# A change to a kernel

A Trainium2 kernel in raw Bass. Each change is traced through the code before it is run; then its result is given, and at the end why.

## The inputs

From the reference program:

~~~python
D_MODEL = 1024
BATCH = 1
SEQ = 512
DEPTH = 2
GRID_W = 64
CTX_LEN = 256
HEAD_DIM = 64
NA_HEADS = 4
NA_WIN_R = 8
NA_WIN_C = 16
ML_HEADS = 4
ML_CONV = 3
ML_CHUNK = 128
MLA_HEADS = 8
MLA_NOPE = 64
MLA_ROPE = 32
MLA_V = 64
Q_LORA = 384
KV_LORA = 256
NA_W = NA_HEADS * HEAD_DIM
ML_W = ML_HEADS * HEAD_DIM
MLA_W = MLA_HEADS * MLA_V
D_MIX = NA_W + ML_W + MLA_W
D_FF = -(-8 * D_MODEL // (3 * 256)) * 256
ROPE_BASE = 10000.0
EPS = 1e-6
Q_BLOCK = 128
NA_SCALE = HEAD_DIM ** -0.5
MLA_SCALE = (MLA_NOPE + MLA_ROPE) ** -0.5
IN_SPLITS = (NA_W, NA_W, NA_W, ML_W, ML_W, ML_W, ML_W, 4 * ML_HEADS, Q_LORA, KV_LORA, MLA_ROPE)
IN_OFFSETS = tuple(sum(IN_SPLITS[:i + 1]) for i in range(len(IN_SPLITS) - 1))
D_IN = sum(IN_SPLITS)
kernel_name = 'hybrid_na_mlstm_mla_dit_block'
_drawn_inputs = setup_inputs
def setup_inputs(seed: int = 0) -> dict:
    key = jax.random.key(seed)
    ks = jax.random.split(key, 24)
    D = D_MODEL
    def nrm(k, shape, s):
        return jax.random.normal(k, shape, jnp.float32) * s
    lin = jnp.linspace(3.0, 6.0, ML_HEADS, dtype=jnp.float32)
    zer = jnp.zeros((ML_HEADS,), jnp.float32)
    gate_base = jnp.concatenate([zer, lin, zer, lin])[None, :]
    return {
        'x': nrm(ks[0], (BATCH, SEQ, D), 1.0),
        'c': nrm(ks[1], (BATCH, D), 1.0),
        'ctx': nrm(ks[2], (BATCH, CTX_LEN, D), 1.0),
        'c_ctx': nrm(ks[3], (D,), 1.0),
        'w_mod': nrm(ks[4], (DEPTH, D, 6 * D), 0.5 * D ** -0.5),
        'b_mod': nrm(ks[5], (DEPTH, 6 * D), 0.02),
        'g_mix': 1.0 + nrm(ks[6], (DEPTH, D), 0.05),
        'g_ffn': 1.0 + nrm(ks[7], (DEPTH, D), 0.05),
        'w_in': nrm(ks[8], (DEPTH, D, D_IN), D ** -0.5),
        'b_gate': gate_base + nrm(ks[9], (DEPTH, 4 * ML_HEADS), 0.1),
        'na_qk_gain': 1.0 + nrm(ks[10], (DEPTH, 2, HEAD_DIM), 0.05),
        'na_rpb': nrm(ks[11], (DEPTH, NA_HEADS, 2 * NA_WIN_R - 1, 2 * NA_WIN_C - 1), 0.2),
        'ml_conv_w': nrm(ks[12], (DEPTH, ML_CONV, 2 * ML_W), ML_CONV ** -0.5),
        'ml_conv_b': nrm(ks[13], (DEPTH, 2 * ML_W), 0.02),
        'ml_head_gain': 1.0 + nrm(ks[14], (DEPTH, ML_HEADS, HEAD_DIM), 0.05),
        'mla_gq': 1.0 + nrm(ks[15], (DEPTH, Q_LORA), 0.05),
        'mla_gkv': 1.0 + nrm(ks[16], (DEPTH, KV_LORA), 0.05),
        'w_uq': nrm(ks[17], (DEPTH, Q_LORA, MLA_HEADS * (MLA_NOPE + MLA_ROPE)), Q_LORA ** -0.5),
        'w_ukv': nrm(ks[18], (DEPTH, KV_LORA, MLA_HEADS * (MLA_NOPE + MLA_V)), KV_LORA ** -0.5),
        'mla_qk_gain': 1.0 + nrm(ks[19], (DEPTH, 2, MLA_NOPE + MLA_ROPE), 0.05),
        'w_out': nrm(ks[20], (DEPTH, D_MIX, D), D_MIX ** -0.5),
        'w_ffn_in': nrm(ks[21], (DEPTH, D, 2 * D_FF), D ** -0.5),
        'w_ffn_out': nrm(ks[22], (DEPTH, D_FF, D), D_FF ** -0.5),
    }
def setup_inputs(seed=0):
    import zlib
    import numpy as np
    out = dict(_drawn_inputs(seed))
    spreads = {}
    factors = {'g_mix': 6.633,
     'na_qk_gain': 8.0,
     'na_rpb': 8.0,
     'ml_conv_b': 36.826,
     'ml_head_gain': 8.0,
     'mla_gq': 8.0,
     'mla_gkv': 8.0,
     'mla_qk_gain': 8.0}
    for name, (base, spread) in spreads.items():
        noise = np.random.default_rng([zlib.crc32(name.encode()), seed]).standard_normal(out[name].shape)
        drawn = base * np.exp(spread * noise) if base else spread * noise
        out[name] = __import__('jax').numpy.asarray(drawn.astype(out[name].dtype))
    for name, factor in factors.items():
        out[name] = (out[name] * factor).astype(out[name].dtype)
    return out
~~~

## The kernel

This version passes the check below. Parts that the changes do not touch are left out, as marked.

~~~python
import concourse.bass as bass
from concourse import mybir
from contextlib import ExitStack
import numpy as np
D_MODEL, SEQ, CTX_LEN, DEPTH = 1024, 512, 256, 2
TOK = CTX_LEN + SEQ
GRID_W, HEAD_DIM = 64, 64
NA_HEADS, NA_WIN_R, NA_WIN_C = 4, 8, 16
ML_HEADS, ML_CHUNK = 4, 128
MLA_HEADS, NOPE, ROPE, V_DIM = 8, 64, 32, 64
QK_DIM = NOPE + ROPE
Q_LORA, KV_LORA = 384, 256
# ... lines 13 to 15 left out
P = 128
KT = D_MODEL // P
TT = TOK // P
CT = CTX_LEN // P
NG = 4 * ML_HEADS
NDR = 2 * NA_WIN_R - 1
NDC = 2 * NA_WIN_C - 1
NEG = -1.0e30
# ... lines 24 to 30 stand in the diff
FF_IN, FF_OUT = [], []
_u = FF0
for _n in FF_GROUPS:
    FF_IN.append(_u)
    FF_OUT.append(_u + 2 * _n)
    _u += 2 * _n + KT
UNITS = _u
RAW = 4
MODU = 12
MODC = 2 * MODU
# ... lines 41 to 47 stand in the diff
C_CONV = 70
C_HG = 86
C_CQ, C_CKV = 88, 91
C_MQ, C_MK = 93, 94
# ... lines 52 to 56 left out
def build(nc, x_t, c_t, w_mod, w_stream, cols, rpb, c_f32, c_rope, c_gate, c_dir, out):
    fp32, fp32r, bf16 = mybir.dt.float32, mybir.dt.float32r, mybir.dt.bfloat16
    ALU, ACT, AX = mybir.AluOpType, mybir.ActivationFunctionType, mybir.AxisListType
    es = ExitStack()
    with es:
        def sb(name, shape, dt=fp32, stack=es):
            return stack.enter_context(nc.sbuf_tensor(name, shape, dt))
        def sem(name):
            return es.enter_context(nc.semaphore(name))
        xres = sb("xres", [P, KT, TOK])
        hhi = sb("hhi", [P, KT, TOK], fp32r)
        hlo = sb("hlo", [P, KT, TOK], fp32r)
# ... lines 69 to 72 left out
        ident = consts[:, 0:P]
        ones = consts[:, P:2 * P]
        ones2 = consts[:, 2 * P:3 * P]
        band = consts[:, 3 * P:3 * P + 256]
# ... lines 77 to 82 stand in the diff
        amix = sb("amix", [P, DEPTH, 2, KT, 2])
        cin = sb("cin", [P, KT, 2])
        csil = sb("csil", [P, KT, 32])
        eps = sb("eps", [P, 1])
        stat = sb("stat", [P, 2, 8])
        psum = es.enter_context(nc.psum_tensor("psum", [P, 8 * 512], fp32))
        def bank(n):
            return psum[:, 512 * n:512 * n + 512]
# ... lines 91 to 126 left out
        def ma_scope(a):
            d = dict(cqhi=a("cqhi", [P, 3, TOK], fp32r), cqlo=a("cqlo", [P, 3, TOK], fp32r),
                     ckhi=a("ckhi", [P, 2, TOK], fp32r), cklo=a("cklo", [P, 2, TOK], fp32r),
                     kr=a("krraw", [P, TOK]), sqk=a("masqk", [P, TOK]), sqq=a("masqq", [P, TOK]),
# ... lines 131 to 137 stand in the diff
                     rec=a("marec", [P, TOK]), of=a("maof", [P, TOK]))
            return d
        def ff_scope(a):
            return dict(uhi=a("uhi", [P, 8, TOK], fp32r), ulo=a("ulo", [P, 8, TOK], fp32r),
                        sa=a("ffsa", [P, 2, TOK]), uf=a("ffuf", [P, 2, TOK]))
        RNG, NRM, NA, ML, MA, FF = (scope(f) for f in (ring_scope, norm_scope, na_scope, ml_scope, ma_scope, ff_scope))
        mrow = RNG["row"]
        dirm = mrow[:, 0:2 * P]
        xin = [sem(f"xin{k}") for k in range(KT)]
# ... lines 147 to 152 left out
        w_used = sem("w_used")
# ... lines 154 to 165 left out
        out_done = sem("out_done")
        sq2, rs2 = sem("head_squares"), sem("head_rsqrt")
        bias_ps, bias_ev, o_ps = sem("bias_ps"), sem("bias_ev"), sem("o_ps")
        ml_t, ml_a, ml_d = sem("ml_tensor"), sem("ml_scalar"), sem("ml_vector")
        ma_t, ma_a, ma_d = sem("ma_tensor"), sem("ma_scalar"), sem("ma_vector")
        bank_full = [sem(f"bank_full{i}") for i in range(4)]
        bank_free = [sem(f"bank_free{i}") for i in range(4)]
        k_proj, q_proj, k_sq, q_sq = sem("k_projected"), sem("q_projected"), sem("k_squares"), sem("q_squares")
        k_r, q_r, k_t, q_t = sem("k_rsqrt"), sem("q_rsqrt"), sem("k_scaled"), sem("q_scaled")
# ... lines 175 to 180 stand in the diff
            for g, n in enumerate(FF_GROUPS):
                if j < at + n:
                    return FF_IN[g] - FF0 + 2 * (j - at)
# ... lines 184 to 188 left out
        def u0(l, off):
            return l * UNITS + off
# ... lines 191 to 194 left out
        def ranges(full):
            return [(CTX_LEN, TOK), (0, CTX_LEN)] if full else [(CTX_LEN, TOK)]
# ... lines 197 to 241 left out
        def lat_x(l, h, i):
            return TT * (MLA_HEADS * l + h) + i + 1
        def lat_back(l, h, i, n):
            at = lat_steps(l) * h + i - n
            return (at // lat_steps(l), at % lat_steps(l)) if at >= 0 else None
        def ring_order():
            order = []
            for l in range(DEPTH):
                full, n = l < DEPTH - 1, lat_steps(l)
                for h in range(-2, MLA_HEADS + 1):
                    now, nxt, nxt2 = 0 <= h < MLA_HEADS, 0 <= h + 1 < MLA_HEADS, 0 <= h + 2 < MLA_HEADS
# ... lines 253 to 282 stand in the diff
        Q_PS = psum[:, 512 * 3:512 * 3 + TOK]
        AV_BANK = 7
        XQ, CQ = slice(0, SEQ), slice(SEQ, TOK)
        def o_rows(h):
            return slice(64 * (h % 2), 64 * (h % 2) + 64), slice(64 - 64 * (h % 2), 128 - 64 * (h % 2))
# ... lines 288 to 290 left out
        def v_pairs(x):
            return x[:, 2:8, :].rearrange("p k t -> p (k t)").rearrange("p (j t n) -> p j t n", j=MLA_HEADS // 2, t=TT)
# ... lines 293 to 365 left out
        def _(act):
            A = nc.scalar.activation
            chain, hi_next, nph, smalls = [0], [0], [0], [0]
            def seq(ins):
                chain[0] += 1
                ins.then_inc(act_chain, 1)
                act.wait_ge(act_chain, chain[0])
# ... lines 373 to 378 left out
            def his(upto):
                while hi_next[0] < min(upto, DEPTH * UNITS):
                    hi(hi_next[0], hi_next[0], first=hi_next[0] < 2)
                    hi_next[0] += 1
            def barrier(next_unit):
                his(next_unit + 2)
                nph[0] += 1
                act.drain().then_inc(act_phase, 1)
                act.wait_ge(pe_phase, nph[0])
                act.wait_ge(dve_phase, nph[0])
# ... lines 389 to 571 left out
            def latent_act(l, full):
                n, scale = lat_steps(l), QK_DIM ** -0.5
                G = lambda h: MLA_HEADS * l + h
                qw = TOK if full else SEQ
                rk, rq = MA["r"][:, 0, :], MA["r"][:, 1, :]
                def filled(*name):
                    at = RINGS[(l,) + name]
                    act.wait_ge(bank_full[at % 4], at // 4 + 1)
                    return bank(RING_BANKS[at % 4]), at % 4
                def probs(h, i):
# ... lines 582 to 586 left out
                    back = lat_back(l, h, i, 3)
# ... lines 588 to 593 left out
                    A(MA["phi"][:, s % 3, :], src, ACT.Exp, scale=scale).then_inc(bank_free[b], 1)
                def v_hi(t):
                    src, b = filled("v", t)
                    v = src.rearrange("p (j a n) -> p j a n", j=MLA_HEADS // 2, a=2)
                    A(v_heads(hhi, t, 0), v[:, :, 0, :], ACT.Copy)
                    A(v_heads(hhi, t, 1), v[:, :, 1, :], ACT.Copy).then_inc(ma_v, 1)
                def k_square(h):
# ... lines 601 to 607 stand in the diff
                        act.wait_ge(k_lo, G(h))
                    for x, (c0, c1) in enumerate(((CTX_LEN, TOK), (0, CTX_LEN))):
                        src, b = filled("sumk", h, x)
                        A(rk[:, c0:c1], src[:, 0:c1 - c0], ACT.Ln, bias=eps[:, 0:1], scale=1.0 / QK_DIM).then_inc(bank_free[b], 1)
                    act.wait_ge(bank_free[b], RINGS[l, "sumk", h, 1] // 4 + 1)
                    A(rk, rk, ACT.Exp, scale=-0.5).then_inc(k_r, 1)
                def q_rsqrt(h):
                    if G(h):
                        act.wait_ge(q_lo, G(h))
                    for x, cs in enumerate((XQ, CQ) if full else (XQ,)):
                        src, b = filled("sumq", h, x)
                        A(rq[:, cs], src[:, 0:cs.stop - cs.start], ACT.Ln, bias=eps[:, 0:1],
                          scale=1.0 / QK_DIM).then_inc(bank_free[b], 1)
                    act.wait_ge(bank_free[b], RINGS[l, "sumq", h, 1 if full else 0] // 4 + 1)
                    A(rq[:, 0:qw], rq[:, 0:qw], ACT.Exp, scale=-0.5).then_inc(q_r, 1)
                def k_round(h):
                    act.wait_ge(k_t, G(h) + 1)
                    A(MA["khi"][0:96, h % 2, :], rk[0:96, :], ACT.Copy).then_inc(k_hi, 1)
                def q_round(h):
                    act.wait_ge(q_t, G(h) + 1)
                    A(MA["qhi"][0:96, h % 2, 0:qw], rq[0:96, 0:qw], ACT.Copy).then_inc(q_hi, 1)
# ... lines 629 to 688 stand in the diff
                                row(h + 1, 1)
            def ff_act(l, full):
                q0 = 0 if full else CTX_LEN
# ... lines 692 to 711 left out
            for l in range(DEPTH):
# ... lines 713 to 715 left out
                barrier(u0(l, NA_QK))
                for pr in range(2):
                    na_pair(l, pr, full)
                    barrier(u0(l, NA_QK) + 2 * pr + 2)
                    att_act(NA, l, "na", (2 * pr, 2 * pr + 1), 1.0)
                    barrier(u0(l, NA_QK) + 2 * pr + 2)
                his(u0(l, ML_G))
                barrier(u0(l, ML_G))
                ml_act(l, full)
# ... lines 725 to 731 stand in the diff
                his(u0(l, FF0) + 2)
                ff_act(l, full)
                barrier(u0(l + 1, 0))
        @block.tensor
        def _(pe):
            mm = nc.tensor.matmul
            nph, nfill = [0], [0]
            def barrier():
                nph[0] += 1
                pe.drain().then_inc(pe_phase, 1)
                pe.wait_ge(act_phase, nph[0])
                pe.wait_ge(dve_phase, nph[0])
            def mm3(dst, ah, al, bh, bl, first, last):
                mm(dst, ah, bh, start=first, stop=False)
                mm(dst, ah, bl, start=False, stop=False)
                return mm(dst, al, bh, start=False, stop=last)
            def unit(u):
                pe.wait_ge(lo_done, u + 1)
                return whi[:, u % 2, :], wlo[:, u % 2, :]
            def feature_unit(u, pair, rr, srch=None, srcl=None, m=P, nk=KT, at=0, done=True, tiles=None, last=None):
                srch, srcl = (hhi, hlo) if srch is None else (srch, srcl)
                wh, wl = whi[:, u % 2, :], wlo[:, u % 2, :]
# ... lines 754 to 875 left out
                def inverse(h, s, b, blk, qt, nk):
                    pe.wait_ge(s_rs, s + 1)
                    if b >= 2:
                        pe.wait_ge(o_lo, b - 1)
                    mm(bank(6 + b % 2)[:, 256 + P * qt:256 + P * qt + P], ones, S["dg"][:, s % 2, :],
                       start=True, stop=True).then_inc(inv_ps, 1)
# ... lines 882 to 1048 left out
            def latent_pe(l, full):
                n = lat_steps(l)
                G = lambda h: MLA_HEADS * l + h
# ... lines 1052 to 1058 left out
                def scores(h, i):
# ... lines 1060 to 1070 left out
                    else:
                        at = RINGS[l, "row", h, 1]
                        pe.wait_ge(bank_free[at % 4], at // 4 + 1)
                        for k in range(CT):
                            ks = slice(P * k, P * k + P)
                            ins = mm3(dst[:, CTX_LEN * k:CTX_LEN * k + CTX_LEN], kh[:, ks], kl[:, ks],
                                      qh[:, CQ], ql[:, CQ], True, True)
                    ins.then_inc(bank_full[b], 1)
                def values(h, i):
# ... lines 1080 to 1087 stand in the diff
                        dst, b = fill("avc", h)
                        for k in range(CT):
                            cs = slice(CTX_LEN * k, CTX_LEN * k + CTX_LEN)
                            ins = mm3(dst[:, 0:CTX_LEN], v_ones(hhi, h, k), v_ones(hlo, h, k), MA["phi"][:, s % 3, cs],
                                      MA["plo"][:, s % 3, cs], k == 0, k == CT - 1)
                        ins.then_inc(bank_full[b], 1)
                def v_tile(t):
                    wh, wl = unit(u0(l, MA_V))
                    dst, b = fill("v", t)
                    for k in range(2):
                        ts, c = slice(P * t, P * t + P), slice(512 * k, 512 * k + 512)
                        mm(dst, MA["ckhi"][:, k, ts], wh[:, c], start=k == 0, stop=False)
# ... lines 1100 to 1119 stand in the diff
                        cs = XQ if r0 else CQ
                        if r0 == 0:
                            pe.wait_ge(k_sq, G(h) + 1)
                        for k in range(3):
# ... lines 1124 to 1132 stand in the diff
                        dst, b = fill("sumk", h, x)
                        mm(dst[:, 0:r1 - r0], ones[0:96, :], MA["sqk"][0:96, r0:r1], start=True, stop=True).then_inc(bank_full[b], 1)
                def q_sums(h):
                    pe.wait_ge(q_sq, G(h) + 1)
                    for x, cs in enumerate((XQ, CQ) if full else (XQ,)):
                        dst, b = fill("sumq", h, x)
                        mm(dst[:, 0:cs.stop - cs.start], ones[0:96, :], MA["sqq"][0:96, cs], start=True, stop=True)\
                            .then_inc(bank_full[b], 1)
                def max_scores(h, t):
                    dst, b = fill("max", h, t)
                    mm(dst, MA["qhi"][0:96, h % 2, P * t:P * t + P], MA["khi"][0:96, h % 2, CTX_LEN:TOK],
                       start=True, stop=True).then_inc(bank_full[b], 1)
                def max_context(h, pair):
                    if pair == 0:
                        pe.wait_ge(k_hi, G(h) + 1)
                        pe.wait_ge(q_hi, G(h) + 1)
                    dst, b = fill("ctx", h, pair)
                    for x in range(2):
                        t = 2 * pair + x
                        ins = mm(dst[:, CTX_LEN * x:CTX_LEN * x + CTX_LEN], MA["qhi"][0:96, h % 2, P * t:P * t + P],
                                 MA["khi"][0:96, h % 2, 0:CTX_LEN], start=True, stop=True)
# ... lines 1154 to 1196 stand in the diff
            def ff_in_unit(u, par, ab, full, tiles=None):
                wh, wl = unit(u)
                dst = ff_psum(par, ab, full)
# ... lines 1200 to 1268 left out
        def _(dve):
            V = nc.vector
            chain, nph, taken = [0], [0], [0]
            def seq(ins):
                chain[0] += 1
                ins.then_inc(dve_chain, 1)
                dve.wait_ge(dve_chain, chain[0])
            def barrier():
                nph[0] += 1
                dve.drain().then_inc(dve_phase, 1)
                dve.wait_ge(pe_phase, nph[0])
                dve.wait_ge(act_phase, nph[0])
# ... lines 1281 to 1602 left out
            def latent_dve(l, full):
                n = lat_steps(l)
                G = lambda h: MLA_HEADS * l + h
                qw = TOK if full else SEQ
                rk, rq, mx = MA["r"][:, 0, :], MA["r"][:, 1, :], MA["mx"]
                def filled(*name):
                    at = RINGS[(l,) + name]
                    dve.wait_ge(bank_full[at % 4], at // 4 + 1)
                    return bank(RING_BANKS[at % 4]), at % 4
                def probs_lo(h, i):
                    s = lat_step(l, h, i)
                    at = RINGS[l, "st", h, i]
                    dve.wait_ge(bank_free[at % 4], at // 4 + 1)
                    V.tensor_tensor(MA["plo"][:, s % 3, :], MA["p"][:, s % 2, :], MA["phi"][:, s % 3, :],
                                    ALU.subtract).then_inc(p_lo, 1)
                def v_lo(t):
                    at = RINGS[l, "v", t]
                    dve.wait_ge(ma_v, TT * l + t + 1)
                    v = bank(RING_BANKS[at % 4]).rearrange("p (j a n) -> p j a n", j=MLA_HEADS // 2, a=2)
                    V.tensor_tensor(v_heads(hlo, t, 0), v[:, :, 0, :], v_heads(hhi, t, 0), ALU.subtract)
                    V.tensor_tensor(v_heads(hlo, t, 1), v[:, :, 1, :], v_heads(hhi, t, 1), ALU.subtract).then_inc(bank_free[at % 4], 1)
                def k_scale(h):
                    dve.wait_ge(k_r, G(h) + 1)
                    V.scalar_tensor_tensor(rk[0:64, :], K_PS[0:64, :], lc[0:64, l, C_MK:C_MK + 1], rk[0:64, :], ALU.mult, ALU.mult)
                    V.tensor_tensor(rk[64:96, :], MA["kr"][64:96, :], rk[64:96, :], ALU.mult).then_inc(k_t, 1)
                def q_scale(h):
                    dve.wait_ge(q_r, G(h) + 1)
                    seq(V.scalar_tensor_tensor(rq[:, 0:qw], Q_PS[:, 0:qw], lc[:, l, C_MQ:C_MQ + 1], rq[:, 0:qw], ALU.mult, ALU.mult))
                    rotate(rq[:, XQ]).then_inc(q_t, 1)
                def k_rest(h):
                    dve.wait_ge(k_hi, G(h) + 1)
                    V.tensor_tensor(MA["klo"][0:96, h % 2, :], rk[0:96, :], MA["khi"][0:96, h % 2, :], ALU.subtract).then_inc(k_lo, 1)
                def q_rest(h):
# ... lines 1636 to 1714 stand in the diff
                for g, n in enumerate(FF_GROUPS):
                    b, bo = u0(l, FF_IN[g]), u0(l, FF_OUT[g])
                    gj, gx = l * HG + j0, l * XPL + (3 + g) * KT
                    for j in range(j0, j0 + n):
                        uf, hi_, lo_ = FF["uf"][:, j % 2, q0:], FF["uhi"][:, j - j0, q0:], FF["ulo"][:, j - j0, q0:]
                        dve.wait_ge(ff_sa, l * HG + j + 1)
                        V.tensor_tensor(uf, FF["sa"][:, j % 2, q0:], ff_psum(j % 2, 1, full), ALU.mult).then_inc(ff_uf, 1)
# ... lines 1722 to 1736 left out
                    mod_mix(1, 1)
            V.memset(csil[:, :, :], 0.0).then_inc(csil_zero, 1)
            V.memset(eps[:, :], EPS).then_inc(ff_free, 2)
# ... lines 1740 to 1745 stand in the diff
            for l in range(DEPTH):
                full = l < DEPTH - 1
                norm_phase(l, 0, True)
                seq(V.drain())
                na_inputs(l)
                barrier()
                for pr in range(2):
                    na_pair(l, pr, full)
                    barrier()
# ... lines 1755 to 1770 left out
def weight_units(w_in, w_uq, w_ukv, w_out, w_ffn_in, w_ffn_out):
# ... lines 1772 to 1779 left out
    for l in range(DEPTH):
        def put(u, *parts):
            flat = np.concatenate([x.reshape(P, -1) for x in parts], axis=1)
            s[l, u, :, :flat.shape[1]] = flat
# ... lines 1784 to 1795 left out
        for at, n in ((0, 0), (64, 1), (32, 2), (96, 3)):
# ... lines 1797 to 1807 left out
        put(MA_KR, r)
        uq = rows(w_uq[l]).reshape(P, Q_LORA // P, MLA_HEADS, QK_DIM)
        uq = np.concatenate([uq, uq[..., NOPE + h2:], uq[..., NOPE:NOPE + h2]], axis=-1)
# ... lines 1811 to 1817 stand in the diff
            put(ML_OUT + j, wo[:, 2:4, 4 * j:4 * j + 4].transpose(0, 2, 1, 3))
        for j in range(4):
            put(MA_OUT + j, wo[:, 4:8, 2 * j:2 * j + 2].transpose(0, 2, 1, 3))
# ... lines 1821 to 1916 left out
def kernel(**inputs):
# ... lines 1918 to 1921 left out
    aps = [nc.dram_tensor(k, v.shape, mybir.dt.from_np(v.dtype), kind="ExternalInput").ap() for k, v in arrays.items()]
    aps.append(nc.dram_tensor("out", (P, KT, SEQ), mybir.dt.float32, kind="ExternalOutput").ap())
# ... lines 1924 to 1927 left out
~~~

## The check

Each version is built for the chip and then run in the instruction-level simulator with its race detector on. The run must end, and the outputs must be finite and agree with the reference within bounds. A version can fail by a data race, a semaphore race, a deadlock, NaN or inf, wrong values, a read of memory that it has not written, or a refusal by the build. The simulator fills memory that was never written with NaN and refuses most reads of bytes that still belong to an earlier tile.

## Change 1, to the kernel above

~~~diff
--- before.py
+++ after.py
@@ -24,7 +24,8 @@
 UW = 1024
 NA_V, NA_QK, NA_OUT = 0, 2, 6
 ML_G, ML_QK, ML_O, ML_V, ML_OUT = 8, 9, 13, 15, 17
-MA_CQ, MA_KR, MA_CKV, MA_V, MA_HEAD, MA_OUT = 19, 22, 23, 25, 26, 30
+MA_CQ, MA_KR, MA_CKV, MA_V, MA_OUT = 19, 22, 23, 26, 30
+MA_HEAD = (25, 27, 28, 29)
 FF0 = 34
 FF_GROUPS = (8, 8, 6)
 assert sum(FF_GROUPS) * P == D_FF
@@ -41,7 +42,7 @@
 MOD_HEAD = 8
 MOD_GATE = 12
 RING = 3
-RING_AT = 21344
+RING_AT = 21216
 C_GMIX, C_GFFN, C_BMOD = 0, 8, 16
 C_NAQ, C_NAK = 64, 66
 C_GI, C_GF, C_GM = 67, 68, 69
@@ -77,6 +78,7 @@
         colmask = consts[:, 3 * P + 256:3 * P + 320]
         msel = consts[:, 3 * P + 320:3 * P + 322]
         identb = sb("identb", [P, P], bf16)
+        identr = sb("identr", [P, P], fp32r)
         dirmask = sb("dirmask", [P, 2, P], bf16)
         lc = sb("lc", [P, DEPTH, NCOL])
         mods = sb("mods", [P, DEPTH, 48, 2])
@@ -131,7 +133,7 @@
                      r=a("mar", [P, 2, TOK]), tab=a("marope", [P, SEQ]), rt=a("mart", [P, SEQ]),
                      qhi=a("maqhi", [P, 2, TOK], fp32r), qlo=a("maqlo", [P, 2, TOK], fp32r),
                      khi=a("makhi", [P, 2, TOK], fp32r), klo=a("maklo", [P, 2, TOK], fp32r),
-                     mx=a("mamax", [P, 16]))
+                     mx=a("mamax", [P, 8]), mn=a("maneg", [P, 8], fp32r))
             with ExitStack() as s:
                 d.update(t=sb("mat", [P, TOK], fp32, s))
             d.update(p=a("map", [P, 2, 512]), phi=a("maphi", [P, 3, 512], fp32r), plo=a("maplo", [P, 3, 512], fp32r),
@@ -175,6 +177,7 @@
         k_hi, q_hi, k_lo, q_lo = sem("k_hi"), sem("q_hi"), sem("k_lo"), sem("q_lo")
         p_lo, av_x, col_max = sem("p_lo"), sem("values_x"), sem("col_max")
         o_rec, o_mul, o_hi, ma_v = sem("o_inverse"), sem("o_scaled"), sem("o_hi"), sem("v_hi")
+        oc_rec, oc_hi = sem("o_inverse_context"), sem("o_hi_context")
         HG = D_FF // P
         def FFU(j):
             at = 0
@@ -253,30 +256,29 @@
                     for i in range(n):
                         if now:
                             order.append((l, "st", h, i))
-                        if h == -2 and i < TT:
-                            order.append((l, "v", i))
-                        if nxt and i == 0:
-                            order += [(l, "sumq", h + 1, x) for x in range(2 if full else 1)]
-                        if nxt and i in (2, 3):
-                            order.append((l, "ctx", h + 1, i - 2))
-                        if nxt and i == 3:
-                            order.append((l, "max", h + 1, 0))
-                        if nxt and i == 4:
-                            order += [(l, "max", h + 1, 1), (l, "max", h + 1, 2)]
-                        if nxt and i == 5:
-                            order.append((l, "max", h + 1, 3))
-                            if full:
-                                order.append((l, "ctx", h + 1, 2))
-                        if nxt2 and i == 4:
-                            order += [(l, "sumk", h + 2, x) for x in range(2)]
+                        if i == 4 and nxt:
+                            order += [(l, "max", h + 1, 0), (l, "max", h + 1, 1)]
+                        if i == 5 and nxt:
+                            order += [(l, "max", h + 1, 2), (l, "max", h + 1, 3)]
+                        if i == 6 and nxt:
+                            order.append((l, "ctx", h + 1, 2))
                         back = lat_back(l, h, i, 2)
                         if back is not None and back[0] < MLA_HEADS and back[1] == TT:
                             order.append((l, "avc", back[0]))
-                        if nxt and i == n - 1:
+                        if i == 3 and nxt:
+                            order += [(l, "ctx", h + 1, 0), (l, "ctx", h + 1, 1)]
+                        if i == 4 and nxt2:
+                            order += [(l, "sumk", h + 2, x) for x in range(2)]
+                        if i == n - 1 and nxt2:
+                            order += [(l, "sumq", h + 2, x) for x in range(2 if full else 1)]
+                        if h == -1 and i < TT:
+                            order.append((l, "v", i))
+                        if i == n - 1 and nxt:
                             order += [(l, "row", h + 1, x) for x in range(2 if full else 1)]
             return {name: at for at, name in enumerate(order)}
-        def o_count(l, h, x):
-            return (2 * h if l < DEPTH - 1 else MLA_HEADS * (DEPTH - 1) * 2 + h) + x
+        def c_done(l, h):
+            at = RINGS[l, "avc", h]
+            return bank_free[at % 4], at // 4 + 1
         RINGS = ring_order()
         RING_BANKS = (0, 1, 2, 6)
         K_PS = psum[:, 512 * 4 + 256:512 * 6]
@@ -601,7 +603,10 @@
                     act.wait_ge(k_proj, G(h) + 1)
                     A(MA["sqk"][0:64, :], K_PS[0:64, :], ACT.Square).then_inc(k_sq, 1)
                 def q_square(h):
-                    act.wait_ge(q_proj, G(h) + 1)
+                    if h % 2:
+                        act.wait_ge(w_used, u0(l, MA_HEAD[h // 2]) + 1)
+                    else:
+                        act.wait_ge(q_proj, G(h) // 2 + 1)
                     A(MA["sqq"][0:96, 0:qw], Q_PS[0:96, 0:qw], ACT.Square).then_inc(q_sq, 1)
                 def k_rsqrt(h):
                     if G(h):
@@ -629,60 +634,58 @@
                 def row(h, x):
                     src, b = filled("row", h, x)
                     cs = (XQ, CQ)[x]
-                    A(MA["qhi"][96:97, h % 2, cs], src[96:97, 0:cs.stop - cs.start], ACT.Copy, scale=-1.0).then_inc(bank_free[b], 1)
-                def inverse(h, x):
+                    A(MA["qhi"][96:97, h % 2, cs], src[0:1, 0:cs.stop - cs.start], ACT.Copy, scale=-1.0).then_inc(bank_free[b], 1)
+                def inverse(h):
                     ro, rs = o_rows(h)
-                    cs = (XQ, CQ)[x]
-                    if x == 0:
-                        act.wait_ge(av_x, lat_x(l, h, TT - 1))
-                        src = bank(AV_BANK)
-                    else:
-                        src, b = filled("avc", h)
-                    m = o_count(l, h, x)
-                    if m:
-                        act.wait_ge(o_mul, m)
-                    seq(A(MA["rec"][ro, cs], src[rs, 0:cs.stop - cs.start], ACT.Ln))
-                    A(MA["rec"][ro, cs], MA["rec"][ro, cs], ACT.Exp, scale=-1.0).then_inc(o_rec, 1)
-                def o_round(h, x):
+                    act.wait_ge(av_x, lat_x(l, h, TT - 1))
+                    if G(h):
+                        act.wait_ge(o_mul, G(h))
+                    seq(A(MA["rec"][ro, XQ], bank(AV_BANK)[rs, :], ACT.Ln))
+                    A(MA["rec"][ro, XQ], MA["rec"][ro, XQ], ACT.Exp, scale=-1.0).then_inc(o_rec, 1)
+                def inverse_context(h):
                     ro, rs = o_rows(h)
-                    cs, ts = (XQ, CQ)[x], (slice(CTX_LEN, TOK), slice(0, CTX_LEN))[x]
-                    act.wait_ge(o_mul, o_count(l, h, x) + 1)
-                    A(hhi[ro, h // 2, ts], MA["of"][ro, cs], ACT.Copy).then_inc(o_hi, 1)
+                    src, b = filled("avc", h)
+                    if h:
+                        act.wait_ge(*c_done(l, h - 1))
+                    seq(A(MA["rec"][ro, CQ], src[rs, 0:CTX_LEN], ACT.Ln))
+                    A(MA["rec"][ro, CQ], MA["rec"][ro, CQ], ACT.Exp, scale=-1.0).then_inc(oc_rec, 1)
+                def o_round(h):
+                    ro, rs = o_rows(h)
+                    act.wait_ge(o_mul, G(h) + 1)
+                    A(hhi[ro, h // 2, CTX_LEN:TOK], MA["of"][ro, XQ], ACT.Copy).then_inc(o_hi, 1)
+                def o_round_context(h):
+                    ro, rs = o_rows(h)
+                    act.wait_ge(*c_done(l, h))
+                    A(hhi[ro, h // 2, 0:CTX_LEN], MA["of"][ro, CQ], ACT.Copy).then_inc(oc_hi, 1)
                 for h in range(-2, MLA_HEADS + 1):
                     now, nxt, nxt2, was = (0 <= x < MLA_HEADS for x in (h, h + 1, h + 2, h - 1))
-                    if nxt2 and h % 2 == 0 and h >= 0:
-                        his(u0(l, MA_HEAD) + (h + 2) // 2 + 2)
-                    if h == MLA_HEADS - 2:
-                        his(u0(l, MA_OUT) + 2)
                     for i in range(n):
                         if now:
                             probs(h, i)
-                        if h == -2 and i < TT:
-                            v_hi(i)
-                            if i == TT - 1:
-                                his(u0(l, MA_HEAD) + 2)
                         if i == 0 and nxt:
                             q_rsqrt(h + 1)
                             k_round(h + 1)
-                        if i == 2:
-                            if nxt:
-                                q_round(h + 1)
-                            if was:
-                                inverse(h - 1, 0)
-                                if full:
-                                    inverse(h - 1, 1)
-                        if i == 3:
-                            if nxt2:
-                                k_square(h + 2)
-                            if was:
-                                o_round(h - 1, 0)
-                        if i == 4:
-                            if nxt2:
-                                q_square(h + 2)
-                            if was and full:
-                                o_round(h - 1, 1)
+                        if i == 0 and h in (1, 3, 6):
+                            his(u0(l, {1: MA_HEAD[2], 3: MA_HEAD[3], 6: MA_OUT + 1}[h]) + 1)
+                        if i == (1 if full else 2) and was:
+                            inverse(h - 1)
+                        if i == 2 and nxt:
+                            q_round(h + 1)
+                        if i == 2 and was and full:
+                            inverse_context(h - 1)
+                        if i == 3 and nxt2:
+                            k_square(h + 2)
+                        if i == 3 and was:
+                            o_round(h - 1)
+                        if i == 4 and was and full:
+                            o_round_context(h - 1)
                         if i == 5 and nxt2:
                             k_rsqrt(h + 2)
+                            q_square(h + 2)
+                        if h == -1 and i < TT:
+                            v_hi(i)
+                        if h == -1 and i == n - 1:
+                            his(u0(l, MA_HEAD[1]) + 1)
                         if i == n - 1 and nxt:
                             row(h + 1, 0)
                             if full:
@@ -725,7 +728,7 @@
                 his(u0(l, MA_CQ))
                 barrier(u0(l, MA_CQ))
                 ma_act(l, full)
-                barrier(u0(l, MA_V))
+                barrier(u0(l, MA_HEAD[0]))
                 latent_act(l, full)
                 barrier(u0(l, MA_OUT))
                 norm_phase(l, 1, full)
@@ -1080,8 +1083,8 @@
                     s = lat_step(l, h, i)
                     pe.wait_ge(p_lo, s + 1)
                     if i < TT:
-                        if i == 0 and o_count(l, h, 0):
-                            pe.wait_ge(o_mul, o_count(l, h, 0) - (1 if full and h else 0))
+                        if i == 0 and G(h):
+                            pe.wait_ge(o_mul, G(h))
                         mm3(bank(AV_BANK), v_ones(hhi, h, i), v_ones(hlo, h, i), MA["phi"][:, s % 3, :],
                             MA["plo"][:, s % 3, :], i == 0, i == TT - 1).then_inc(av_x, 1)
                     else:
@@ -1100,20 +1103,18 @@
                         mm(dst, MA["cklo"][:, k, ts], wh[:, c], start=False, stop=False)
                         ins = mm(dst, MA["ckhi"][:, k, ts], wl[:, c], start=False, stop=k == 1)
                     ins.then_inc(bank_full[b], 1)
-                def k_project(h):
-                    wh, wl = unit(u0(l, MA_HEAD) + h // 2)
+                def k_project(h, r0, r1):
+                    wh, wl = unit(u0(l, MA_HEAD[h // 2]))
                     if G(h):
-                        pe.wait_ge(k_t, G(h))
-                    for r0, r1 in ranges(True):
-                        if r0 == 0 and G(h):
-                            pe.wait_ge(q_t, G(h))
-                        for k in range(2):
-                            c = 512 * (h % 2) + 384 + 64 * k
-                            ins = mm3(K_PS[0:64, r0:r1], wh[:, c:c + 64], wl[:, c:c + 64],
-                                      MA["ckhi"][:, k, r0:r1], MA["cklo"][:, k, r0:r1], k == 0, k == 1)
-                    ins.then_inc(k_proj, 1)
+                        pe.wait_ge(q_t if r0 == 0 else k_t, G(h))
+                    for k in range(2):
+                        c = 512 * (h % 2) + 384 + 64 * k
+                        ins = mm3(K_PS[0:64, r0:r1], wh[:, c:c + 64], wl[:, c:c + 64],
+                                  MA["ckhi"][:, k, r0:r1], MA["cklo"][:, k, r0:r1], k == 0, k == 1)
+                    if r0 == 0:
+                        ins.then_inc(k_proj, 1)
                 def q_project(h):
-                    wh, wl = unit(u0(l, MA_HEAD) + h // 2)
+                    wh, wl = unit(u0(l, MA_HEAD[h // 2]))
                     if G(h):
                         pe.wait_ge(q_t, G(h))
                     for r0, r1 in ranges(full):
@@ -1124,9 +1125,7 @@
                             c = 512 * (h % 2) + P * k
                             ins = mm3(Q_PS[:, cs], wh[:, c:c + P], wl[:, c:c + P],
                                       MA["cqhi"][:, k, r0:r1], MA["cqlo"][:, k, r0:r1], k == 0, k == 2)
-                    ins.then_inc(q_proj, 1)
-                    if h % 2:
-                        pe.drain().then_inc(w_used, 1)
+                    ins.then_inc(w_used if h % 2 else q_proj, 1)
                 def k_sums(h):
                     pe.wait_ge(k_sq, G(h) + 1)
                     for x, (r0, r1) in enumerate(ranges(True)):
@@ -1154,43 +1153,49 @@
                     ins.then_inc(bank_full[b], 1)
                 def max_row(h, x):
                     dst, b = fill("row", h, x)
-                    pe.wait_ge(col_max, (2 * G(h) if full else MLA_HEADS * (DEPTH - 1) + G(h)) + x + 1)
+                    if x == 0:
+                        pe.wait_ge(col_max, G(h) + 1)
+                    else:
+                        at = RINGS[l, "ctx", h, 2]
+                        pe.wait_ge(bank_free[at % 4], at // 4 + 1)
                     for t in range(2 if x else 4):
-                        c = 12 + t if x else 8 + t
-                        ins = mm(dst[96:97, P * t:P * t + P], MA["mx"][:, c:c + 1], ident, start=True, stop=True)
+                        c = 4 + t if x else t
+                        ins = mm(dst[0:1, P * t:P * t + P], MA["mn"][:, c:c + 1], identr[:, :], start=True, stop=True)
                     ins.then_inc(bank_full[b], 1)
                 for h in range(-2, MLA_HEADS + 1):
                     now, nxt, nxt2 = (0 <= x < MLA_HEADS for x in (h, h + 1, h + 2))
                     for i in range(n):
                         if now:
                             scores(h, i)
-                        if h == -2 and i < TT:
+                        if i == 2 and nxt2:
+                            k_project(h + 2, CTX_LEN, TOK)
+                        if i == 3 and nxt2:
+                            k_project(h + 2, 0, CTX_LEN)
+                        if i == 4 and nxt:
+                            max_scores(h + 1, 0)
+                            max_scores(h + 1, 1)
+                        if i == 4 and nxt2:
+                            q_project(h + 2)
+                        if i == 5 and nxt:
+                            max_scores(h + 1, 2)
+                            max_scores(h + 1, 3)
+                        if i == 6 and nxt:
+                            max_context(h + 1, 2)
+                        back = lat_back(l, h, i, 2)
+                        if back is not None and back[0] < MLA_HEADS:
+                            values(*back)
+                        if i == 3 and nxt:
+                            max_context(h + 1, 0)
+                            max_context(h + 1, 1)
+                        if i == 4 and nxt2:
+                            k_sums(h + 2)
+                        if i == n - 1 and nxt2:
+                            q_sums(h + 2)
+                        if h == -1 and i < TT:
                             v_tile(i)
                             if i == TT - 1:
                                 pe.drain().then_inc(w_used, 1)
-                        if nxt and i == 0:
-                            q_sums(h + 1)
-                        if nxt2 and i == 2:
-                            k_project(h + 2)
-                        if nxt and i in (2, 3):
-                            max_context(h + 1, i - 2)
-                        if nxt and i == 3:
-                            max_scores(h + 1, 0)
-                        if nxt2 and i == 3:
-                            q_project(h + 2)
-                        if nxt and i == 4:
-                            max_scores(h + 1, 1)
-                            max_scores(h + 1, 2)
-                        if nxt and i == 5:
-                            max_scores(h + 1, 3)
-                            if full:
-                                max_context(h + 1, 2)
-                        if nxt2 and i == 4:
-                            k_sums(h + 2)
-                        back = lat_back(l, h, i, 2)
-                        if back is not None and back[0] < MLA_HEADS:
-                            values(*back)
-                        if nxt and i == n - 1:
+                        if i == n - 1 and nxt:
                             max_row(h + 1, 0)
                             if full:
                                 max_row(h + 1, 1)
@@ -1636,79 +1641,80 @@
                     dve.wait_ge(q_hi, G(h) + 1)
                     V.tensor_tensor(MA["qlo"][0:96, h % 2, 0:qw], rq[0:96, 0:qw], MA["qhi"][0:96, h % 2, 0:qw],
                                     ALU.subtract).then_inc(q_lo, 1)
+                def v_ones_set():
+                    one = ones[:, 0:64].unsqueeze(1).broadcast_to([P, TT, 64])
+                    for j in range(MLA_HEADS // 2):
+                        V.tensor_scalar(v_pairs(hhi)[:, j, :, 64:128], one, 1.0, None, ALU.mult)
+                        V.tensor_scalar(v_pairs(hlo)[:, j, :, 64:128], one, 0.0, None, ALU.mult)
                 def max_x(h, t):
                     src, b = filled("max", h, t)
                     V.tensor_reduce(mx[:, t:t + 1], src, AX.X, ALU.max).then_inc(bank_free[b], 1)
                 def max_c(h, pair):
                     src, b = filled("ctx", h, pair)
-                    c = (4, 6, 12)[pair]
-                    ins = V.tensor_reduce(mx[:, c:c + 2], src.rearrange("p (t k) -> p t k", t=2), AX.X, ALU.max)
-                    ins.then_inc(bank_free[b], 1)
+                    dst = MA["mn"][:, 4:6] if pair == 2 else mx[:, 4 + 2 * pair:6 + 2 * pair]
+                    V.tensor_reduce(dst, src.rearrange("p (t k) -> p t k", t=2), AX.X, ALU.max).then_inc(bank_free[b], 1)
                 def max_both(h):
                     at = RINGS[l, "max", h, 3]
                     dve.wait_ge(bank_free[at % 4], at // 4 + 1)
-                    V.tensor_tensor(mx[:, 8:12], mx[:, 0:4], mx[:, 4:8], ALU.max).then_inc(col_max, 1)
-                def o_scale(h, x):
+                    V.tensor_tensor(MA["mn"][:, 0:4], mx[:, 0:4], mx[:, 4:8], ALU.max).then_inc(col_max, 1)
+                def o_scale(h):
                     ro, rs = o_rows(h)
-                    cs = (XQ, CQ)[x]
-                    m = o_count(l, h, x)
-                    dve.wait_ge(o_rec, m + 1)
-                    if x == 0:
-                        if m:
-                            dve.wait_ge(o_hi, m)
-                        V.tensor_tensor(MA["of"][ro, cs], bank(AV_BANK)[ro, :], MA["rec"][ro, cs], ALU.mult).then_inc(o_mul, 1)
-                    else:
-                        at = RINGS[l, "avc", h]
-                        seq(V.tensor_tensor(MA["of"][ro, cs], bank(RING_BANKS[at % 4])[ro, 0:CTX_LEN], MA["rec"][ro, cs], ALU.mult))
-                        V.drain().then_inc(bank_free[at % 4], 1)
-                        V.drain().then_inc(o_mul, 1)
-                def o_rest(h, x):
+                    dve.wait_ge(o_rec, G(h) + 1)
+                    if G(h):
+                        dve.wait_ge(o_hi, G(h))
+                    V.tensor_tensor(MA["of"][ro, XQ], bank(AV_BANK)[ro, :], MA["rec"][ro, XQ], ALU.mult).then_inc(o_mul, 1)
+                def o_scale_context(h):
                     ro, rs = o_rows(h)
-                    cs, ts = (XQ, CQ)[x], (slice(CTX_LEN, TOK), slice(0, CTX_LEN))[x]
-                    dve.wait_ge(o_hi, o_count(l, h, x) + 1)
-                    V.tensor_tensor(hlo[ro, h // 2, ts], MA["of"][ro, cs], hhi[ro, h // 2, ts], ALU.subtract)
-                one = ones[:, 0:64].unsqueeze(1).broadcast_to([P, TT, 64])
-                for j in range(MLA_HEADS // 2):
-                    V.tensor_scalar(v_pairs(hhi)[:, j, :, 64:128], one, 1.0, None, ALU.mult)
-                    V.tensor_scalar(v_pairs(hlo)[:, j, :, 64:128], one, 0.0, None, ALU.mult)
+                    at = RINGS[l, "avc", h]
+                    dve.wait_ge(oc_rec, h + 1)
+                    if h:
+                        dve.wait_ge(oc_hi, h)
+                    V.tensor_tensor(MA["of"][ro, CQ], bank(RING_BANKS[at % 4])[ro, 0:CTX_LEN], MA["rec"][ro, CQ],
+                                    ALU.mult).then_inc(bank_free[at % 4], 1)
+                def o_rest(h):
+                    ro, rs = o_rows(h)
+                    dve.wait_ge(o_hi, G(h) + 1)
+                    V.tensor_tensor(hlo[ro, h // 2, CTX_LEN:TOK], MA["of"][ro, XQ], hhi[ro, h // 2, CTX_LEN:TOK], ALU.subtract)
+                def o_rest_context(h):
+                    ro, rs = o_rows(h)
+                    dve.wait_ge(oc_hi, h + 1)
+                    V.tensor_tensor(hlo[ro, h // 2, 0:CTX_LEN], MA["of"][ro, CQ], hhi[ro, h // 2, 0:CTX_LEN], ALU.subtract)
                 for h in range(-2, MLA_HEADS + 1):
                     now, nxt, was = (0 <= x < MLA_HEADS for x in (h, h + 1, h - 1))
                     for i in range(n):
-                        if h == -2 and i < TT:
-                            v_lo(i)
                         if i == 0 and nxt:
                             k_scale(h + 1)
                         if i == 1 and nxt:
                             q_scale(h + 1)
-                        if i == 2:
-                            if was:
-                                o_scale(h - 1, 0)
-                                if full:
-                                    o_scale(h - 1, 1)
-                            if nxt:
-                                k_rest(h + 1)
-                                q_rest(h + 1)
-                        if i == 3:
-                            if nxt:
-                                max_c(h + 1, 0)
-                                max_c(h + 1, 1)
-                            if was:
-                                o_rest(h - 1, 0)
-                        if i == 4:
-                            if nxt:
-                                max_x(h + 1, 0)
-                                max_x(h + 1, 1)
-                            if was and full:
-                                o_rest(h - 1, 1)
+                        if i == 2 and was:
+                            o_scale(h - 1)
+                        if i == 2 and nxt:
+                            k_rest(h + 1)
+                            q_rest(h + 1)
+                        if i == 3 and was and full:
+                            o_scale_context(h - 1)
+                        if i == 3 and nxt:
+                            max_c(h + 1, 0)
+                            max_c(h + 1, 1)
+                        if i == 4 and nxt:
+                            max_x(h + 1, 0)
+                            max_x(h + 1, 1)
                         if i == 5 and nxt:
                             max_x(h + 1, 2)
                             max_x(h + 1, 3)
                             max_both(h + 1)
-                            if full:
-                                max_c(h + 1, 2)
-                                V.drain().then_inc(col_max, 1)
+                        if i == 6 and nxt:
+                            max_c(h + 1, 2)
+                        if i == 4 and was:
+                            o_rest(h - 1)
+                        if i == 5 and was and full:
+                            o_rest_context(h - 1)
                         if now:
                             probs_lo(h, i)
+                        if h == -1 and i < TT:
+                            if i == 0:
+                                v_ones_set()
+                            v_lo(i)
             def ff_dve(l, full):
                 q0 = 0 if full else CTX_LEN
                 j0 = 0
@@ -1740,6 +1746,7 @@
             V.memset(stat[:, :, :], 0.0).then_inc(x_free, 2)
             dve.wait_ge(const_in, 48)
             V.tensor_copy(identb[:, :], ident)
+            V.tensor_copy(identr[:, :], ident)
             V.tensor_copy(dirmask[:, :, :], dirm.rearrange("p (d s) -> p d s", d=2))
             seq(V.tensor_scalar(lc[:, :, C_NAQ:C_NAQ + 2], lc[:, :, C_NAQ:C_NAQ + 2],
                                 HEAD_DIM ** -0.5, None, ALU.mult))
@@ -1811,7 +1818,7 @@
         ukv = rows(w_ukv[l]).reshape(P, KV_LORA // P, MLA_HEADS, NOPE + V_DIM)
         put(MA_V, ukv[..., NOPE:])
         for j in range(MLA_HEADS // 2):
-            put(MA_HEAD + j, uq[:, :, 2 * j], ukv[:, :, 2 * j, :NOPE], uq[:, :, 2 * j + 1], ukv[:, :, 2 * j + 1, :NOPE])
+            put(MA_HEAD[j], uq[:, :, 2 * j], ukv[:, :, 2 * j, :NOPE], uq[:, :, 2 * j + 1], ukv[:, :, 2 * j + 1, :NOPE])
         wo = rows(w_out[l]).reshape(P, KT, KT, P)
         for j in range(2):
             put(NA_OUT + j, wo[:, 0:2, 4 * j:4 * j + 4].transpose(0, 2, 1, 3))
~~~

### Trace

1. Hunks in order.
 - Units: `MA_V` becomes 26 and `MA_HEAD` becomes (25, 27, 28, 29).
 - `RING_AT` drops by 128, and `identr` (fp32r [P, P]) is added.
 - `mamax` shrinks to 8 columns, and `maneg` (fp32r, 8 columns) is added.
 - Semaphores `oc_rec` and `oc_hi` are added.
 - `ring_order` is rewritten over banks 0, 1, 2, 6; `o_count` gives way to `c_done`.
 - ACT: `q_square` has new waits, `row` reads partition 0, `inverse` and `o_round` are split by context, and the schedule and `his` calls move.
 - PE: `values` wait, split `k_project`, `w_used` on the last `q_project` matmul, `max_row` through `mn` and `identr`, new schedule.
 - DVE: ones set later, maxima into `mn`, split output scaling, new schedule; `identr` copied from `ident`.
 - Host: `put(MA_HEAD[j], ...)`.

2. Space. `identr` costs 128 × 4 = 512 bytes per partition. `RING_AT` falls by 128 words, also 512 bytes. `mx` plus `mn` is 16 columns, as before. Growth outside the scopes and the shift agree.

3. Weight units. Unit 25 serves heads 0 and 1. Its last use is `q_project(1)` at h = -1, i = 4, which raises `w_used` to 26 (layer 0). `v_tile(5)` then drains and raises it to 27 for unit 26. `q_project(3)`, `(5)`, `(7)` finish units 27, 28, 29 at h = 1, 3, 5. ACT rounds unit 27 at h = -1, i = 6, unit 28 at h = 1, unit 29 at h = 3, and 30 and 31 at h = 6. Each is after its slot's former user and before PE needs it: h = 0, 2 and 4 at i = 2 for the first three. The odd `q_square(1)` waits for 26, and the even ones wait for 1, 2, 3, 4. TensorE completes matmuls in order, so the counts hold.

4. `max_row`. `mn` columns 0:4 come from `max_both` and 4:6 from `max_c` pair 2; both are written before the waits on `col_max` and on the free of `ctx 2`. `identr` is written in the DVE prologue. The matmul output is [1, 128] at partition 0, and ACT reads `src[0:1]` into row 96. Whether the builder objects to a max reduce into fp32r is not printed; a max accumulates no sum. Rounding the offset moves one shared softmax shift, so values should survive.

5. PSUM bank 4. `Q_PS` spans words 1536 to 2303, so its context part is the lower half of bank 4. `K_PS` starts at 2304, the upper half of bank 4. The latent part of `k_project` writes only bank 5 and waits on `k_t`; the context part waits on `q_t`. PE writes are covered. A read pair remains: ACT now runs `k_rsqrt(h + 2)` and then `q_square(h + 2)`, while DVE `k_scale` waits only on `k_r`. At h >= 0 in layer 0, `probs_lo(h, 6)` needs ACT's later `probs(h, 6)`, which orders them. At h = -1, `v_lo(5)` needs `v_hi(5)`, which follows. At h = -2, DVE has nothing, so `q_square(0)` and `k_scale(0)` may read bank 4 together. The Trainium skill's PSUM page counts ScalarE against VectorE reads of one bank and quadrant as a collision. ACT starts with bank 3's 512 columns, so actual overlap is schedule-dependent. This is a possible fault.

6. Does the ring order match the PE fills? At i = 4 the order lists st, max 0, max 1, sumk 0, sumk 1; PE issues scores, the two maxima, `q_project`, `values`, `k_sums`. At i = 3 it lists st, ctx 0, ctx 1. At i = 6 it lists st, ctx 2, sumq 0, sumq 1, row 0, row 1, and PE does `scores`, `max_context(h + 1, 2)`, `q_sums`, then `max_row` twice. `avc` falls at i = 1 in both. The order agrees name for name.

7. Can each fill obtain its bank? The ring has four slots, so entry a reuses the bank of a - 4 and must follow its free. The body of `fill` is left out, but the consumers wait `at // 4 + 1` on `bank_full` and `bank_free`, so a fill needs `bank_free[at % 4]` at `at // 4`. In layer 0, n is 7: `ctx 2` is used only at i = 6, and the context step is i = TT = 6.
 Take h = -1, i = 6. Call the index of `("sumq", 1, 0)` a. Then `("sumq", 1, 1)` is a + 1, `("row", 0, 0)` is a + 2 and `("row", 0, 1)` is a + 3. The next entry, at h = 0, i = 0, is `("st", 0, 0)` = a + 4. Thus `scores(0, 0)` needs the bank of `("sumq", 1, 0)`.

8. Who frees `("sumq", 1, 0)`? Only ACT's `q_rsqrt(1)`, by its `ACT.Ln` with `.then_inc(bank_free[b], 1)`. It is called under `if i == 0 and nxt: q_rsqrt(h + 1)` at h = 0. In that same trip the line before it is `if now: probs(h, i)`. `probs(0, 0)` makes `phi` from the scores of this step and frees "st"; `probs_lo(h, i)` waits on that free under `RINGS[l, "st", h, i]`. So it must first see `("st", 0, 0)` full.
 The cycle is: PE `scores(0, 0)` waits for the free of `sumq(1, 0)`; ACT reaches that free only after `probs(0, 0)`; `probs(0, 0)` waits for `scores(0, 0)`. PE cannot step past its wait, and ACT is strict FIFO.

9. Is there an escape? An extra increment on that bank could open it. `v_lo`, `max_x`, `max_c`, `row`, `k_rsqrt` and `o_scale_context` each free their own entry once, and none is spare. Both rows are consumed at h = -1, i = 6 on ACT, but their banks are a + 2 and a + 3. In the removed order, "sumq" came after `st` at i = 0 and was consumed there after `probs`; only the rows stood between trips. Moving `q_sums` to i = n - 1 while `q_rsqrt` stayed behind `probs` at i = 0 creates the wait. In layer 1 only sumq 0 and row 0 intervene, so the gap is 2 and that case is clear; layer 0 comes first.

10. Remaining places. `rec` and `of` reuse is guarded by `o_mul`, `o_hi`, `c_done` and `oc_hi`. `o_rest_context` at i = 5 follows `oc_hi`. `v_ones_set` precedes `v_lo(0)`, and the first `values` waits on `p_lo`, later on the DVE queue. Nothing further outranks the cycle.

11. Weighing. The bank 4 read pair at h = -2 is earlier, but it depends on timing and on read pairs being reported. The ring cycle at layer 0, h = 0, i = 0 holds on every schedule. The forecast is a hang, with PE and ACT waiting on each other through `bank_free` and `bank_full`.

Verdict before the run: it deadlocks (chance of passing: 8 in 100).

### Result

The version failed with a data race.

~~~text
PsumBankConflict: PSUM bank conflict (core 0): DVE READ(psum) and the earlier Activation READ(psum) both use PSUM bank 4, partitions 0-31, and nothing orders them: the earlier instruction is Activation instruction #259 and engine DVE is only synchronized with Activation instructions through #258.
Prior Instruction I-1314 : ACT Activation wait:S[q_projected]>=1 out=[dt.float32@masqq_set:[[768, 96], [1, 768]]] in=[dt.float32@psum_set+1536:[[4096, 96], [1, 768]], 0, 1, 0] func=ActivationFunctionType.Square  update:S[q_squares]++1
Current Instruction I-16858 : DVE TensorScalarPtr wait:S[k_rsqrt]>=1 out=[dt.float32@mar_set:[[1536, 64], [1, 768]]] in=[dt.float32@psum_set+2304:[[4096, 64], [1, 768]], dt.float32@lc_set+94:[[190, 64], [1, 1]], dt.float32@mar_set:[[1536, 64], [1, 768]]] op0=AluOpType.mult reverse0=False op1=AluOpType.mult reverse1=False apply_transpose=False is_tensor_scalar_addr=False is_scalar_tensor_tensor=True is_tensor_tensor_scan=False negate_second_output=False 
~~~

## Trying a fix

Step 5 found it: #259 is `q_square(0)`, I-1314; I-16858 is `k_scale(0)` on DVE, whose `k_r` wait reaches only #258. `q_square` must precede the `k_r` increment. Steps 7 and 8 hold too, so `q_rsqrt` must free its banks before `probs(h, 0)`.

~~~diff
--- before.py
+++ after.py
@@ -661,8 +661,9 @@
                     now, nxt, nxt2, was = (0 <= x < MLA_HEADS for x in (h, h + 1, h + 2, h - 1))
                     for i in range(n):
+                        if i == 0 and nxt:
+                            q_rsqrt(h + 1)
                         if now:
                             probs(h, i)
                         if i == 0 and nxt:
-                            q_rsqrt(h + 1)
                             k_round(h + 1)
                         if i == 0 and h in (1, 3, 6):
@@ -681,6 +682,6 @@
                             o_round_context(h - 1)
                         if i == 5 and nxt2:
+                            q_square(h + 2)
                             k_rsqrt(h + 2)
-                            q_square(h + 2)
                         if h == -1 and i < TT:
                             v_hi(i)
~~~

With `q_square` ahead of `k_rsqrt`, the `k_r` wait in `k_scale` covers both ACT reads. Its input comes from `q_project` at i = 4, so no new cycle appears. `q_rsqrt` needs only `q_sums`, queued before the rows, and frees both banks that `scores(0, 0)` and `scores(0, 1)` reuse. Ring order and semaphore counts stay as they are. The remaining risk is a fault in left-out lines or in the rounded softmax offset. Chance of passing: 77 in 100.

The patched version passed the check.

The run confirms both swaps together: no race and no hang; it was not run on a chip. The patch cures the race by covering `q_square` with `k_r`. `k_rsqrt` now waits behind `q_square`, and `probs(h, 0)` behind `q_rsqrt(h + 1)`, which gives up some freedom on ACT. `q_rsqrt` needs more than `q_sums`: for every head after the first it also waits on `q_lo`. That count comes from `q_rest` of the head before, which DVE runs at i = 2 of an earlier trip, so no cycle follows. The `q_rsqrt` move was not tested alone, so the hang it is meant to prevent is recounted from the code, not shown by a run.

## Why change 1 failed

The Trainium skill's PSUM page gives the rule: two engines that access one bank and quadrant at the same time collide, reads included, even at disjoint words. The message shows that the check asks for an order between such accesses.

The original kernel squared at i == 4 and ran `k_rsqrt` at i == 5, so in-order ACT made `k_r` cover the Square.

A chip can be harmed: overlapping ScalarE and VectorE reads raise the collision error and mostly return wrong data. Whether these two overlap in time was not tested on a chip.

The trace in hindsight. Step 5 found the exact pair, then left it as "schedule-dependent". Step 11 repeated that it "depends on timing and on read pairs being reported". The assumption was that an overlap in time is needed. The check asks for an ordering, and the printed code has none. The fault is therefore certain to the checker and is met at the first `k_scale`, before h = 0.

Steps 7 and 8, recounted, hold as far as the printed lines go. A hang there is likely but was not run: the race came first, and the body of `fill` is left out. The patched version does not have that wait, since `q_rsqrt(h + 1)` runs ahead of `probs(h, 0)`.

Step 9's gap of 2 for layer 1 misses one place: at h = -1 the entry `("v", 5)` also stands between sumq 0 and row 0, so the gap there is 3. It is still below 4, so that case stays clear.

Step 5 also skipped layer 1. There `qw` is SEQ, so the part of `Q_PS` that is read stays in bank 3 and the pair does not arise.

To carry over. When a change moves a PSUM access on one engine past the increment another engine waits for, list the PSUM banks each view spans. Treat an unordered pair of accesses by two engines in one bank and quadrant, two reads included, as a certain report, whatever the timing.
